# A change to a kernel

A Trainium2 kernel in Tile. Each change is traced through the code before it is run; then its result is given, and at the end why.

## The inputs

From the reference program:

~~~python
D_MODEL = 1024
BATCH = 1
SEQ = 512
DEPTH = 2
DEC_BATCH = 8
DEC_SEQ = 4
PAST_LEN = 4096
PAGE_SIZE = 128
N_MIXERS = 2
N_CONV_LAYERS = (DEPTH + 1) // 2
N_RET_LAYERS = DEPTH // 2
CONV_WIDTH = 3
N_HEADS = 4
QK_DIM = D_MODEL
HEAD_DK = QK_DIM // N_HEADS
V_DIM = 2 * D_MODEL
HEAD_DV = V_DIM // N_HEADS
RET_IN = 2 * QK_DIM + 2 * V_DIM
CHUNK = 128
D_FF = -(-8 * D_MODEL // (3 * 256)) * 256
RMS_EPS = 1e-6
GN_EPS = 1e-6
ROPE_BASE = 10000.0
kernel_name = "hybrid_shortconv_retention_decode_step"
_drawn_inputs = setup_inputs
def setup_inputs(seed: int = 0) -> dict:
    key = jax.random.key(seed)
    ks = jax.random.split(key, 16)
    nrm = jax.random.normal
    D = D_MODEL
    return {
        "x_prompt": nrm(ks[0], (BATCH, SEQ, D), jnp.float32),
        "x_sample": nrm(ks[1], (DEC_BATCH, DEC_SEQ, D), jnp.float32),
        "state_conv": nrm(ks[2], (N_CONV_LAYERS, DEC_BATCH, CONV_WIDTH - 1, D), jnp.float32),
        "state_ret": 0.5 * nrm(ks[3], (N_RET_LAYERS, DEC_BATCH, N_HEADS, HEAD_DK, HEAD_DV), jnp.float32),
        "norm_mix": 1.0 + 0.02 * nrm(ks[4], (DEPTH, D), jnp.float32),
        "norm_ffn": 1.0 + 0.02 * nrm(ks[5], (DEPTH, D), jnp.float32),
        "conv_w_in": nrm(ks[6], (N_CONV_LAYERS, D, 3 * D), jnp.float32) * D ** -0.5,
        "conv_w": nrm(ks[7], (N_CONV_LAYERS, CONV_WIDTH, D), jnp.float32) * CONV_WIDTH ** -0.5,
        "conv_w_out": nrm(ks[8], (N_CONV_LAYERS, D, D), jnp.float32) * D ** -0.5,
        "ret_w_in": nrm(ks[9], (N_RET_LAYERS, D, RET_IN), jnp.float32) * D ** -0.5,
        "ret_gn": 1.0 + 0.02 * nrm(ks[10], (N_RET_LAYERS, V_DIM), jnp.float32),
        "ret_w_out": nrm(ks[11], (N_RET_LAYERS, V_DIM, D), jnp.float32) * V_DIM ** -0.5,
        "ffn_w_gate": nrm(ks[12], (DEPTH, D, D_FF), jnp.float32) * D ** -0.5,
        "ffn_w_up": nrm(ks[13], (DEPTH, D, D_FF), jnp.float32) * D ** -0.5,
        "ffn_w_down": nrm(ks[14], (DEPTH, D_FF, D), jnp.float32) * D_FF ** -0.5,
        "final_norm": 1.0 + 0.02 * nrm(ks[15], (D,), jnp.float32),
    }
def setup_inputs(seed=0):
    import zlib
    import numpy as np
    out = dict(_drawn_inputs(seed))
    spreads = {}
    factors = {'norm_ffn': 3.157, 'ret_gn': 7.439, 'final_norm': 2.848}
    for name, (base, spread) in spreads.items():
        noise = np.random.default_rng([zlib.crc32(name.encode()), seed]).standard_normal(out[name].shape)
        drawn = base * np.exp(spread * noise) if base else spread * noise
        out[name] = __import__('jax').numpy.asarray(drawn.astype(out[name].dtype))
    for name, factor in factors.items():
        out[name] = (out[name] * factor).astype(out[name].dtype)
    return out
~~~

## The kernel

This version passes the check below. Parts that the changes do not touch are left out, as marked.

~~~python
from contextlib import ExitStack
import concourse.bass as bass
import concourse.tile as tile
from concourse import mybir
from concourse._compat import with_exitstack
F32 = mybir.dt.float32
F32R = mybir.dt.float32r
AF = mybir.ActivationFunctionType
ALU = mybir.AluOpType
P = 128
D = 1024
KT = D // P
SEQ = 512
NB = 8
DS = 4
NS = NB * DS
T = SEQ + NS
HT = T // 2
NH = 4
DV = 512
# ... lines 21 to 23 left out
KP = KT // 2
# ... lines 25 to 29 left out
LATE = 3
# ... lines 31 to 38 left out
def hybrid_decode_kernel(ctx: ExitStack, tc: tile.TileContext, a: dict, o: dict):
    nc = tc.nc
    const = ctx.enter_context(tc.tile_pool(name="const", bufs=1))
    resid = ctx.enter_context(tc.tile_pool(name="resid", bufs=1))
    wts = ctx.enter_context(tc.tile_pool(name="wts", bufs=3))
    uid = [0]
    def nm(s):
        uid[0] += 1
        return f"{s}_{uid[0]}"
    ps = ctx.enter_context(tc.tile_pool(name="ps", bufs=2, space=bass.MemoryType.PSUM))
    kinds, at = ["m"], [0]
    def wide(kind):
        kinds[0], at[0] = kind, 0
    def psum():
        kind = kinds[0][at[0] % len(kinds[0])]
        at[0] += 1
        if kind == "s":
            return [bank(), bank()]
        return ps.tile([P, 2, 512], F32, tag="mm", name=nm("mm"), bufs=2)
    def bank():
        return ps.tile([P, 512], F32, tag="sm", name=nm("sm"), bufs=4)
    def half(pt, hf):
        return pt[hf] if isinstance(pt, list) else pt[:, hf, :]
    def each(fn, pt, *aps):
        if isinstance(pt, list):
            for hf in range(2):
                fn(pt[hf][:, :HT], *[ap[:, hf, :] for ap in aps])
        else:
            fn(pt[:, :, :HT], *aps)
# ... lines 68 to 74 left out
    ones = const.tile([P, P], F32, tag="ones", name="ones")
    nc.vector.memset(ones, 1.0)
# ... lines 77 to 88 left out
    x = [resid.tile([P, T], F32, tag=f"x{k}", name=f"x{k}") for k in range(KT)]
    xh = [resid.tile([P, T], F32R, tag=f"xh{k}", name=f"xh{k}") for k in range(KT)]
    xl = [resid.tile([P, T], F32R, tag=f"xl{k}", name=f"xl{k}") for k in range(KT)]
    sqacc = resid.tile([P, T], F32, tag="sqacc", name="sqacc")
    sqlast = resid.tile([P, T], F32, tag="sqlast", name="sqlast")
    R = resid.tile([P, 2, HT], F32, tag="R", name="R")
# ... lines 95 to 98 left out
    def load_piece(src, n, parts=False, sw=None, keep=None, adding=False):
        if sw is None:
            w = wts.tile([P, n], F32, tag="w", name=nm("w"))
            wh, wl = parts2(n)
        else:
            w = sw.tile([P, n], F32, tag="w2", name=nm("w2"))
            wh, wl = parts2(n, sw, ("h2", "l2"))
        def load(c=slice(0, n), queue=nc.sync):
            last_load[0] = queue.dma_start(w[:, c], src[:, c])
        def parted(c=slice(0, n)):
            if adding:
                return split_adding(wh, wl, w, src)
            return split(wh[:, c], wl[:, c], w[:, c])
        if keep is not None:
            keep.append(w)
        if parts:
            return wh, wl, load, parted
        load()
        parted()
        return wh, wl
    last_product = [None]
    def mm3(out, lh, ll, rh, rl, start, stop):
        nc.tensor.matmul(out, lh, rh, start=start, stop=False, skip_group_check=True)
        nc.tensor.matmul(out, lh, rl, start=False, stop=False, skip_group_check=True)
        last_product[0] = nc.tensor.matmul(out, ll, rh, start=False, stop=stop, skip_group_check=True)
    def project(pt, wh, wl, off, ah, al, first=True, last=True, ks=None, hfs=(0, 1), weave=iter(())):
        ks = list(ks or range(len(ah)))
        for k in ks:
            c = slice(off + k * P, off + (k + 1) * P)
            for i, (w, act) in enumerate(((wh, ah), (wh, al), (wl, ah))):
                for hf in hfs:
                    last_product[0] = nc.tensor.matmul(
                        half(pt, hf)[:, :HT],
                        w[:, c],
                        act[k][:, hf * HT : (hf + 1) * HT],
                        start=(first and k == ks[0] and i == 0),
                        stop=(last and k == ks[-1] and i == 2),
                    )
            next(weave, None)
# ... lines 138 to 140 left out
    def split(dh, dl, src):
        h = nc.scalar.activation(dh, src, AF.Copy)
        last_low[0] = nc.vector.tensor_sub(dl, src, dh.bitcast(F32))
        return h
    def split_adding(dh, dl, w, src):
        nc.scalar.activation(dh, w, AF.Copy)
        nc.scalar.activation(dl, dh.bitcast(F32), AF.Copy, scale=-1.0)
        nc.gpsimd.dma_start(dl, src, accum_op=ALU.add)
    def split_x(kt, gain, c=slice(0, T)):
        h = nc.scalar.activation(xh[kt][:, c], x[kt][:, c], AF.Copy, scale=gain)
# ... lines 151 to 155 left out
    def square_sum(kt, pool, tag="sq", bufs=2, c=slice(0, T), first=0, last=KT - 1, add=None):
# ... lines 157 to 161 left out
        else:
            sq = pool.tile([P, T], F32, tag=tag, name=nm("sq"), bufs=bufs) if pool else sqlast
# ... lines 164 to 172 left out
    def rms_scale(sample=False, pt=None, rest=4):
        n = 6 if sample else 5
        pt = pt or psum()
        ms = half(pt, 0)[:, 496:502]
        cols = [slice(tt * P, (tt + 1) * P) for tt in range(4)] + [slice(T - P, T), slice(SEQ, T)]
        for tt in range(n):
            lhs = sqacc[:, cols[tt]]
            if tt == 5:
                lhs = sqlast[:, :P]
                nc.vector.tensor_copy(
                    lhs.rearrange("p (g c) -> p g c", c=NS),
                    sqacc[:, SEQ:].unsqueeze(1).to_broadcast([P, P // NS, NS]),
# ... lines 185 to 189 left out
        for _ in range(rest):
            yield
        for tt, hf, at, lo, hi in (
            (0, 0, 0, 0, P), (1, 0, P, 0, P), (2, 0, 2 * P, 0, HT - 2 * P),
            (2, 1, 0, HT - 2 * P, P), (3, 1, 3 * P - HT, 0, P), (4, 1, SEQ - HT, P - NS, P),
        ):
            spread(half(pt, hf)[:, at : at + hi - lo], tt, lo, hi)
        each(lambda p, r: nc.scalar.activation(r, p, AF.Copy), pt, R)
# ... lines 198 to 201 left out
    def residual(kt, pt):
        def add(p, xk):
            last_residual[0] = nc.vector.tensor_add(xk, xk, p)
        each(add, pt, halves(x[kt]))
    wide("mmss")
    with ExitStack() as c0:
        low = c0.enter_context(tc.tile_pool(name="cv0", bufs=1, reuse_waits="tile"))
        one = c0.enter_context(tc.tile_pool(name="cv1", bufs=1, reuse_waits="tile"))
        tp = c0.enter_context(tc.tile_pool(name="cv", bufs=2, reuse_waits="tile"))
        high = c0.enter_context(tc.tile_pool(name="cv2", bufs=1, side="right", reuse_waits="tile"))
        fs = one.tile([P, KT, NB, 6], F32, tag="fs", name="fs")
        cs = one.tile([P, KT, 18], F32, tag="cs", name="cs")
        R2 = one.tile([P, 2, HT], F32, tag="R2", name="R2")
        st = one.tile([P, KT, NB, 2], F32, tag="st", name="st")
        yhh = low.tile([P, KT, T], F32R, tag="yh", name="yh")
        yll = high.tile([P, KT, T], F32R, tag="yl", name="yl")
        yh, yl = [[t[:, k, :] for k in range(KT)] for t in (yhh, yll)]
        def start():
            pieces = [load_piece(a["cvin"][j], KT * P, parts=True) for j in range(3)]
            parts = [slice(0, P), slice(P, KP * P), slice(KP * P, KT * P)]
            nc.sync.dma_start(x[0], a["xT"][0])
            nc.scalar.dma_start(vec, a["vec"])
            pieces[0][2](parts[0])
            pieces[1][2](parts[0], nc.scalar)
            queued = last_load[0]
# ... lines 227 to 233 stand in the diff
            steps = [lambda c=slice(hf * HT, (hf + 1) * HT): split_x(0, g_mix(0, 0), c) for hf in range(2)]
            steps[1:1] = [lambda: pieces[0][3](parts[0])]
            steps += [lambda p=p: p[3](parts[0]) for p in pieces[1:]]
            for kt in range(1, KT):
                steps.append(lambda kt=kt: split_x(kt, g_mix(0, kt)))
                nc.sync.dma_start(x[kt], a["xT"][kt])
                if kt in (1, 3):
                    for p in pieces:
                        p[2](parts[1 + kt // 3])
                        steps.append(lambda p=p, kt=kt: p[3](parts[1 + kt // 3]))
# ... lines 244 to 253 left out
            pts = [psum() for _ in range(3)]
            for kt in range(KT):
                for p, pt in zip(pieces, pts):
                    project(pt, p[0], p[1], 0, xh, xl, kt == 0, kt == KT - 1, ks=[kt])
            return pts
        def products(f, weave=iter(())):
            pts = []
            for j in range(3):
                wh, wl = load_piece(a["cvin"][3 * f + j], KT * P)
                pt = psum()
                project(pt, wh, wl, 0, xh, xl, weave=weave)
                pts.append(pt)
            return pts
        def scaled(f, pts, raw=None):
            out = []
            for i, r in enumerate((R, R2)):
                d = raw[i] if raw else tp.tile([P, 2, HT], F32, tag=f"bc{i}", name=nm("bc"))
                if raw:
                    nc.vector.tensor_mul(d, d, r)
                else:
                    each(lambda p, di, ri: nc.vector.tensor_mul(di, p, ri), pts[i], d, r)
                out.append(d)
            return out
        def mix(f, pts, raw=None):
            bR, cR = scaled(f, pts, raw)
            ph = pts[2]
            u = tp.tile([P, 2 + T], F32, tag="u", name=nm("u"))
            nc.gpsimd.memset(u[:, 0:2], 0.0)
            each(lambda p, ui, ci: nc.vector.tensor_mul(ui, ci, p), ph, halves(u[:, 2:]), cR)
            nc.gpsimd.tensor_copy(
                fs[:, f, :, 2:6], u[:, 2 + SEQ :].rearrange("p (b s) -> p b s", b=NB)
            )
            y = tp.tile([P, T], F32, tag="y", name=nm("y"))
            ys = y[:, SEQ:].rearrange("p (b s) -> p b s", b=NB)
            nc.scalar.activation(y[:, :SEQ], u[:, 0:SEQ], AF.Copy, scale=w_cv(0, f))
            nc.vector.tensor_scalar_mul(ys, fs[:, f, :, 0:4], w_cv(0, f))
            for j in (1, 2):
                nc.vector.scalar_tensor_tensor(
                    y[:, :SEQ], u[:, j : j + SEQ], w_cv(j, f), y[:, :SEQ], op0=ALU.mult, op1=ALU.add
# ... lines 293 to 296 left out
            nc.gpsimd.tensor_copy(cs[:, f, 0:2], u[:, SEQ : SEQ + 2])
# ... lines 298 to 300 left out
            by = tp.tile([P, T], F32, tag="by", name=nm("by"))
            nc.vector.tensor_mul(by, y, bR.rearrange("p a b -> p (a b)"))
            split(yh[f], yl[f], by)
        steps = rms_scale()
        pts = [start()]
        raw = []
        for i in range(2):
            d = tp.tile([P, 2, HT], F32, tag=f"bc{i}", name=nm("bc"))
            each(lambda p, di: nc.scalar.activation(di, p, AF.Copy), pts[0][i], d)
            raw.append(d)
        pts.append(products(1, steps))
        nc.vector.tensor_mul(R2, R, R)
        mix(0, pts[0], raw)
        mix(1, pts[1])
# ... lines 315 to 318 left out
        for n in PAIRED[0]:
            wh, wl = load_piece(a["cvout"][n], KT * P)
            pt = psum()
            project(pt, wh, wl, 0, yh, yl)
            residual(n, pt)
# ... lines 324 to 332 left out
    def mixed(wh, wl, w, src):
        n = KP * P
        nc.scalar.activation(wh, w, AF.Copy)
        nc.vector.tensor_sub(wl[:, :n], w[:, :n], wh[:, :n].bitcast(F32))
        nc.scalar.activation(wl[:, n:], wh[:, n:].bitcast(F32), AF.Copy, scale=-1.0)
        nc.gpsimd.dma_start(wl[:, n:], src[:, n:], accum_op=ALU.add)
    def weights7(src1, src2, sw):
# ... lines 340 to 353 left out
        p2 = parts2(2 * n, sw, ("h2", "l2"))
        split(*p2, w2)
        p3 = parts2(2 * n)
        mixed(*p3, w3, src2)
        p4 = parts2(n, sw, ("h4", "l4"))
        split(*p4, w4)
        def part(p, at):
            return [t[:, at * n : (at + 1) * n] for t in p]
        return {
            1: part(p1, 0), 2: part(p1, 1), 6: part(p2, 0), 5: part(p2, 1),
            7: part(p3, 0), 4: part(p3, 1), 3: part(p4, 0),
        }
    OPERAND = {1: 0, 5: 1, 2: 2, 3: 3, 7: 4, 6: 5, 4: 6}
    class Job:
# ... lines 368 to 373 left out
        def product(self, out, which, first):
            wh, wl = self.w[which]
            at, n = OPERAND[which], len(self.oh)
            for k in range(n):
                c = slice(k * P, (k + 1) * P)
                for i, (w, b) in enumerate(((wh, self.oh), (wh, self.ol), (wl, self.oh))):
                    last = nc.tensor.matmul(
                        out, w[:, c], b[k][:, at, :],
# ... lines 382 to 384 left out
                if which not in (5, 6, 2):
                    with tc.issue_after(last.ins):
                        next(self.weave, None)
        def begin(self):
            self.a = bank()[:, :HT]
            self.product(self.a, 1, True)
            self.take("u1", self.a)
        def middle(self):
            for which in (5, 6) if self.lead else (6, 5):
                if which == 6:
                    self.product(self.a, 6, False)
                    self.take("u2", self.a)
                else:
                    self.c = bank()[:, :HT]
# ... lines 399 to 425 left out
    def summed(dst, finish):
        def take(what, src):
            d = dst()
            at = {"1": d[:, 0, :HT], "2": d[:, 0, HT:], "3": d[:, 1, HT:]}
# ... lines 430 to 436 left out
    def ffn(layer, next_gain):
        with ExitStack() as c1:
            tp = c1.enter_context(tc.tile_pool(name=f"ff{layer}", bufs=4, reuse_waits="tile"))
            sw = c1.enter_context(tc.tile_pool(name=f"sw{layer}", bufs=1, reuse_waits="tile"))
            fp = c1.enter_context(tc.tile_pool(name=f"ffp{layer}", bufs=2, reuse_waits="tile"))
            one = c1.enter_context(tc.tile_pool(name=f"ffo{layer}", bufs=1, reuse_waits="tile"))
            lp = c1.enter_context(tc.tile_pool(name=f"ffl{layer}", bufs=1, reuse_waits="tile"))
# ... lines 444 to 458 left out
            def operand(kt):
# ... lines 460 to 464 left out
                nc.scalar.activation(where, halves(x[kt]), AF.Copy, scale=g_ffn(layer, kt))
                return (operands_left if kt < KP else operands_rest)(f, oh[k], ol[k])
            def gate_up(m):
                made = {}
                def tile2(tag):
                    if tag not in made:
                        made[tag] = tp.tile([P, 2, T], F32, tag="gu", name=nm(tag))
                    return made[tag]
                def gate(what, src):
                    g = tile2("g")
                    r = R.rearrange("p a b -> p (a b)").unsqueeze(1).to_broadcast([P, 2, T])
                    if what == "c21":
                        nc.scalar.activation(g[:, 1, :HT], src, AF.Copy)
                    elif what == "c12":
                        nc.vector.tensor_mul(g, g, r)
                        nc.scalar.activation(g, g, AF.Silu)
                        nc.vector.tensor_mul(g, g, r)
                def up(what, src):
                    g, u = tile2("g"), tile2("u")
                    if what == "c21":
                        nc.vector.tensor_mul(u[:, 1, :HT], src, g[:, 1, :HT])
                    elif what == "c22":
                        nc.vector.tensor_mul(u[:, 1, HT:], u[:, 1, HT:], g[:, 1, HT:])
# ... lines 488 to 500 left out
            def group_weights(n, ms, spare=False):
                c = slice(ms[0] * P, (ms[-1] + 1) * P)
# ... lines 503 to 508 left out
            def down(ms, order):
# ... lines 510 to 514 left out
                for n in order[:lead]:
                    ahead[n] = group_weights(n, ms), psum()
                    project(ahead[n][1], *ahead[n][0], 0, ah, al, last=False, ks=older)
                for n in order:
                    if n in ahead:
                        (wh, wl), pt = ahead[n]
                        project(pt, wh, wl, 0, ah, al, first=False, ks=(g - 1, 2 * g - 1))
                    else:
                        wh, wl = group_weights(n, ms, ms[-1] < HJ - 1 and n % 2 == 1)
                        pt = psum()
                        project(pt, wh, wl, 0, ah, al)
                    residual(n, pt)
                    if ms[-1] == HJ - 1:
                        if next_gain is not None and n % KP not in held:
                            split_x(n, next_gain(n))
                        square_sum(n, tp, "gu", 4, first=order[0], last=made_in[-1])
                if next_gain is not None and ms[-1] == HJ - 1:
                    for n in order:
# ... lines 533 to 537 left out
            for kt in PAIRED[layer]:
                made = operand(kt)
                with ExitStack() as held:
                    if kt == KT - 1:
                        held.enter_context(tc.issue_after(made.ins))
                        held.enter_context(tc.issue_after(last_low[0].ins))
# ... lines 544 to 550 left out
            steps = rms_scale(rest=9)
# ... lines 552 to 559 left out
    def final(ms, acts, group_weights, fp, tp):
        ah, al = acts
        ws = [group_weights(n, ms) for n in range(KT - LATE, KT)]
        sums = {}
        def products(hf):
            c = slice(hf * HT, (hf + 1) * HT)
            for n in range(KT - LATE, KT):
                wh, wl = ws[n - KT + LATE]
                pt = [None, None]
                pt[hf] = bank()
                project(pt, wh, wl, 0, ah, al, hfs=(hf,))
                nc.vector.tensor_add(x[n][:, c], x[n][:, c], half(pt, hf)[:, :HT])
                square_sum(n, tp, "gu", 4, c=c, add=nc.vector)
                yield
        def gained(hf):
            c = slice(hf * HT, (hf + 1) * HT)
            y = [fp.tile([P, 4, HT], F32, tag="f", name=nm("ya")), tp.tile([P, 4, HT], F32, tag="gu", name=nm("yb"))]
            for kt in range(KT):
                with tc.issue_after(last_square[0].ins) if hf and kt == KT - 2 else ExitStack():
                    nc.scalar.activation(y[kt // 4][:, kt % 4, :], x[kt][:, c], AF.Copy, scale=g_fin(kt))
            return y
        def scale(hf):
            pt = bank()
            mq = pt[:, 496:499]
            for i, at in enumerate((0, P, HT - P)):
                cols = slice(hf * HT + at, hf * HT + at + P)
# ... lines 586 to 589 left out
            for i, (lo, hi) in enumerate(((0, P), (0, P), (3 * P - HT, P))):
                last_spread[0] = spread(pt[:, i * P : i * P + hi - lo], i, lo, hi)
            sums[hf] = pt[:, :HT]
        def out(hf, y, w):
            yy = y[w // 2][:, w % 2 * 2 : w % 2 * 2 + 2, :]
            if w == 0:
                with tc.issue_after(last_square[0].ins):
                    nc.scalar.activation(R[:, hf, :], sums[hf], AF.Copy)
                for i in range(2):
                    nc.gpsimd.tensor_tensor(yy[:, i, :], yy[:, i, :], R[:, hf, :], op=ALU.mult)
            else:
                nc.vector.tensor_mul(yy, yy, sums[hf].unsqueeze(1).to_broadcast([P, 2, HT]))
# ... lines 602 to 604 left out
        def idle(n, ins):
            with tc.issue_after(ins):
                wm = bank()
                for _ in range(n):
                    last_spread[0] = nc.tensor.matmul(wm[:, :P], ones, ones, start=True, stop=True)
# ... lines 610 to 619 left out
        rest = scale(1)
        with tc.issue_after(last_spread[0].ins):
            next(rest)
        idle(5, last_sum[1].ins)
        y1 = gained(1)
        out(0, y0, 2)
        out(0, y0, 3)
        drain(rest)
        for w in range(4):
            out(1, y1, w)
    ffn(0, lambda kt: g_mix(1, kt))
# ... lines 631 to 636 stand in the diff
        qm = one.tile([P, 2, 4, 2, 8], F32, tag="qm", name="qm")
        scp = one.tile([P, P], F32R, tag="scp", name="scp")
        nc.gpsimd.memset(scp.bitcast(F32), 0.0)
        nc.gpsimd.memset(qm, 0.0)
        places = one.tile([NS, 4, P], F32R, tag="places", name="places")
        with tc.issue_after(last_residual[0].ins):
            nc.vector.tensor_copy(places, cb[:NS, 800 : 800 + 4 * P].rearrange("p (w c) -> p w c", w=4))
        sum4 = one.tile([P, NS], F32R, tag="sum4", name="sum4")
        part4 = one.tile([P, 2, NS], F32, tag="part4", name="part4")
        for i in range(2):
            nc.vector.tensor_add(
                part4[:, i, :], ident[:, 2 * i * NS : (2 * i + 1) * NS], ident[:, (2 * i + 1) * NS : (2 * i + 2) * NS]
            )
        nc.vector.tensor_add(sum4, part4[:, 0, :], part4[:, 1, :])
        xs = one.tile([P, KT, NS], F32, tag="xs", name="xs")
        for kt in range(KT):
            nc.vector.tensor_scalar_mul(xs[:, kt, :], x[kt][:, SEQ:], g_mix(1, kt))
        def grouped(t):
            return t.rearrange("p (g c) -> p g c", g=4)
        def placed(out, hi, lo, w):
            nc.tensor.matmul(out, places[:, 2 * w, :], hi, start=True, stop=False)
            nc.tensor.matmul(out, places[:, 2 * w + 1, :], lo, start=False, stop=True)
        cos, sin = sqacc, sqlast
        def token_tiles(tt):
# ... lines 661 to 671 stand in the diff
            steps = rms_scale(True, [bank(), bank()])
            ws = [load_piece(a["rtqk"][0, 2 + dt], KT * P) for dt in range(2)]
            pts = [psum() for _ in ws]
            for part in (MADE[:KP], MADE[KP:]):
                for (wh, wl), pt in zip(ws, pts):
                    first = part[0] == MADE[0]
                    project(pt, wh, wl, 0, xh, xl, first, not first, ks=part, weave=iter(()) if first else steps)
            qw, qpt = load_piece(a["rtqk"][0, 0], KT * P), [bank(), bank()]
            project(qpt, *qw, 0, xh, xl, weave=steps)
            drain(steps)
            for i, t in enumerate((cos, sin)):
                nc.sync.dma_start(t, a["rope"][i])
            for which in (1, 0):
                qk_scale(st, which)
                for dt in range(2 if which else 1):
                    qk_rotate(st, which, dt, pts[dt] if which else qpt)
        def qk_scale(st, which):
            gi = halves(st["gt"][:, which, :])
            nc.vector.tensor_mul(gi, gi, R)
        def qk_project(h, st, which, dt, inside=None):
            wh, wl = load_piece(a["rtqk"][h, which * 2 + dt], KT * P)
            pt = [bank(), bank()] if inside else psum()
            if inside:
                project(pt, wh, wl, 0, xh, xl, last=False, ks=range(KP))
                inside()
                project(pt, wh, wl, 0, xh, xl, first=False, ks=range(KP, KT))
            else:
                project(pt, wh, wl, 0, xh, xl)
            qk_rotate(st, which, dt, pt)
        def qk_rotate(st, which, dt, pt):
            r = st["rot"][which]
            each(
                lambda p, ri, gi: nc.vector.tensor_mul(ri, p, gi), pt, halves(r[:, dt, :]), halves(st["gt"][:, which, :])
            )
# ... lines 706 to 712 stand in the diff
            nc.vector.tensor_mul(r[:, 1, :], r[:, 1, :], cos)
            nc.vector.tensor_sub(r[:, 0, :], r[:, 0, :], t0)
# ... lines 715 to 722 stand in the diff
            pv = [bank() for _ in range(4)]
            pvs = psum()
            raw = []
            for c in range(4):
                wh, wl = load_piece(a["rtv"][h, c], 2 * DV, keep=raw)
                for k2 in range(2):
                    kt = 2 * c + k2
                    cw = slice(k2 * DV, (k2 + 1) * DV)
                    for tt in range(4):
# ... lines 732 to 735 left out
                if c % 2:
                    for g in range(4):
                        kt = 2 * c - 2 + g
                        nc.tensor.matmul(
                            pvs[g * NS : (g + 1) * NS, 0, :], xs[:, kt, :],
                            raw[kt // 2][:, kt % 2 * DV : (kt % 2 + 1) * DV],
                            start=(c == 1), stop=(c == 3), skip_group_check=True,
                        )
                if c == 1:
                    qk_split(h, st, 1)
                    qk_split(h, st, 0)
                    sample_scores(h, st)
                    for dt in range(2):
                        qsrc = st["rot"][0][:, dt, SEQ:].rearrange("p (g r s) -> p g r s", g=4, r=2)
                        for r in range(2):
                            nc.vector.tensor_scalar_mul(
# ... lines 752 to 765 stand in the diff
            for tt in range(4):
                nc.scalar.activation(vh[:, tt, :], pv[tt], AF.Copy, scale=rN[:, tt : tt + 1])
                nc.vector.scalar_tensor_tensor(
                    vl[:, tt, :], pv[tt], rN[:, tt : tt + 1], vh[:, tt, :].bitcast(F32),
                    op0=ALU.mult, op1=ALU.subtract,
                )
            st["v"] = (vh, vl, v2)
        def keys(h, st):
            krot = st["rot"][1]
            pt = psum()
# ... lines 776 to 784 left out
            pt = psum()
            for dt in range(2):
                nc.tensor.transpose(pt[:NS, 0, token_tiles(dt)], krot[:, dt, SEQ:], ident)
            k2 = tp.tile([NS, 2, 2 * P], F32R, tag="vs", name=nm("k2"), bufs=1)
            split(k2[:, 0, :], k2[:, 1, :], pt[:NS, 0, : 2 * P])
            st["kn"] = (knh, knl, k2)
        def state(h, st, c):
            knh, knl, k2 = st["kn"]
            vh, vl, v2 = st["v"]
            if c == 0:
                st["state"] = [bank(), bank()]
                st["mid"] = [
                    tp.tile([P, 2, DV], F32R, tag=t, name=nm("mid"), bufs=1) for t in ("rot0", "mid")
                ]
            for dt, pt in enumerate(st["state"]):
                for jt in (2 * c, 2 * c + 1):
                    at = slice((jt % 2) * 256 + dt * P, (jt % 2) * 256 + (dt + 1) * P)
                    mm3(
                        pt, knh[:, jt // 2, at], knl[:, jt // 2, at],
                        vh[:, jt, :], vl[:, jt, :], jt == 0, jt % 2 == 1,
                    )
            for dt, pt in enumerate(st["state"]):
                if c == 0:
                    split(st["mid"][0][:, dt, :], st["mid"][1][:, dt, :], pt)
                else:
                    so = tp.tile([P, DV], F32, tag="yn", name=nm("so"), bufs=2)
                    nc.scalar.activation(so, pt, AF.Copy)
                    nc.sync.dma_start(o["retp"][h, dt], so)
        def sample_operands(h, st):
            k2, v2 = st["kn"][2], st["v"][2]
            pt = psum()
            placed(pt[:, 0, :], *v2, 0)
            placed(pt[:, 1, : 2 * P], k2[:, 0, :], k2[:, 1, :], 1)
            vs = tp.tile([P, DV], F32R, tag="vs", name=nm("vs"), bufs=1)
            nc.scalar.activation(vs, pt[:, 0, :], AF.Copy)
# ... lines 820 to 823 left out
        def gate_project(h, st, n, inside=None):
            if n == 0:
                st["gate"] = tp.tile([P, 4, T], F32, tag="gate", name=nm("gate"), bufs=1)
            wh, wl = load_piece(a["rtg"][h, n], KT * P)
            pt = [bank(), bank()] if inside else psum()
            if inside:
                project(pt, wh, wl, 0, xh, xl, last=False, ks=range(KP))
                inside()
                project(pt, wh, wl, 0, xh, xl, first=False, ks=range(KP, KT))
            else:
                project(pt, wh, wl, 0, xh, xl)
            g = halves(st["gate"][:, n, :])
            each(lambda p, gi, r: nc.vector.tensor_mul(gi, p, r), pt, g, R)
            nc.scalar.activation(g, g, AF.Silu)
            nc.scalar.activation(g, g, AF.Copy, scale=g_ret(h * 4 + n))
        def scores(h, st, c):
# ... lines 840 to 843 left out
            pt = bank()
            cs = slice(c * 256, (c + 1) * 256)
            for i in range(2):
                js = token_tiles(2 * c + i)
                for dt in range(2):
                    mm3(
                        pt[:, i * 256 : (i + 1) * 256], kh[:, dt, js], kl[:, dt, js],
                        qh[:, dt, cs], ql[:, dt, cs], dt == 0, dt == 1,
                    )
            sf = tp.tile([P, 384], F32, tag="rt0", name=nm("sf"), bufs=1)
# ... lines 854 to 867 stand in the diff
            vh, vl, _ = st["v"]
            qh, ql = st["q"]
            mh, ml = st["mid"]
            c = it // 2
            pt = bank()
            ts_ = token_tiles(it)
            for dt in range(2 * c):
                mm3(pt, qh[:, dt, ts_], ql[:, dt, ts_], mh[:, dt, :], ml[:, dt, :], dt == 0, False)
            for jt in range(2 * c, it + 1):
                at = token_tiles((it % 2) if jt % 2 == 0 else 2)
                mm3(
                    pt, st["sh"][:, c, at], st["sl"][:, c, at], vh[:, jt, :], vl[:, jt, :], jt == 0, jt == it,
                )
            return pt
        def gated(h, st, yn, it, pt=None):
            pt = bank() if pt is None else pt
            for n in range(4):
                last_product[0] = nc.tensor.transpose(pt[:, token_tiles(n)], yn[:, token_tiles(n)], ident)
            if it < 4:
                gs = st["gate"][:, :, token_tiles(it)]
                nc.vector.tensor_mul(gs, gs, pt.rearrange("p (n t) -> p n t", n=4))
            else:
                gs = st["gate"][:, :, SEQ:].rearrange("p n (g c) -> p n g c", g=4)
                ys = pt.rearrange("p (n g c) -> p n g c", n=4, g=4)[:, :, :, 0:8]
                nc.vector.tensor_mul(gs, gs, ys)
        def gated_pair(h, st, *pair):
            pt = psum()
            for i, (yn, it) in enumerate(pair):
                gated(h, st, yn, it, pt[:, i, :])
        def sample_scores(h, st):
            qrot, krot = st["rot"]
            pt = psum()
            for dt in range(2):
                nc.tensor.matmul(
                    pt[:NS, 0, :NS], krot[:, dt, SEQ:], qrot[:, dt, SEQ:], start=(dt == 0), stop=(dt == 1)
                )
            ss = tp.tile([NS, NS], F32, tag="ss", name=nm("ss"), bufs=1)
            nc.vector.tensor_mul(ss, pt[:NS, 0, :NS], mask_s[:NS])
            s2 = tp.tile([NS, 2, NS], F32R, tag="s2", name=nm("s2"), bufs=1)
            split(s2[:, 0, :], s2[:, 1, :], ss)
            placed(pt[:, 1, :NS], s2[:, 0, :], s2[:, 1, :], 1)
            nc.scalar.activation(grouped(scp)[:, :, 0:8], grouped(pt[:, 1, :NS]), AF.Copy)
        rets_in = a["rets"].rearrange("(g r) h d p v -> r h d p g v", r=2)
        rets_out = o["rets"].rearrange("(g r) h d p v -> r h d p g v", r=2)
        def states_load(h, st, i):
            r, dt = RD[i]
            S = st["S"][i] = sp.tile([P, 4, DV], F32, tag="S", name=nm("S"))
            nc.sync.dma_start(S, rets_in[r, h, dt])
        def sample_outputs(h, st, i):
            r, dt = RD[i]
            if i == 0:
                st["po"] = bank()
                nc.tensor.matmul(st["po"], scp, st["vs"], start=True, stop=False, skip_group_check=True)
            for g in range(4):
                last_product[0] = nc.tensor.matmul(
                    st["po"][32 * g : 32 * g + 8, :], qm[:, dt, g, r, :], st["S"][i][:, g, :],
                    start=False, stop=(i == 3), skip_group_check=True,
                )
        def states_update(h, st, i):
            r, dt = RD[i]
            S, vs, kns = st["S"][i], st["vs"], st["kns"]
            pus = [psum() for _ in range(2)]
            with tc.issue_after(last_product[0].ins):
                for g in range(4):
                    gs = slice(32 * g, 32 * g + 32)
                    nc.tensor.matmul(
                        pus[g // 2][:, g % 2, :], kns[gs, r, token_tiles(dt)], vs[gs, :], start=True, stop=True
                    )
            for w, pu in enumerate(pus):
                Si = S[:, 2 * w : 2 * w + 2, :]
                nc.vector.scalar_tensor_tensor(Si, Si, _gamma(h) ** 4, pu, op0=ALU.mult, op1=ALU.add)
            nc.sync.dma_start(rets_out[r, h, dt], S)
        def out_project(h, st, rest=None):
            yhh = vp.tile([P, 4, T], F32R, tag="vyh", name=nm("yh"), bufs=1)
# ... lines 942 to 968 stand in the diff
        qk_project(0, st, 0, 1)
        for h in range(NH):
            more = h + 1 < NH
            value(h, st)
            st["S"] = {}
            for i in range(3):
                states_load(h, st, i)
            gate_project(h, st, 0)
            sample_operands(h, st)
# ... lines 978 to 982 left out
            if more:
                gate_project(h, st, 2)
                gate_project(h, st, 3)
            sample_outputs(h, st, 0)
            states_update(h, st, 0)
            states_load(h, st, 3)
            yn0 = normalized(inner(h, st, 0))
            sample_outputs(h, st, 1)
# ... lines 991 to 998 stand in the diff
                with tc.issue_after(last_product[0].ins):
                    qk_project(h + 1, nxt, 1, 0)
                with tc.issue_after(last_product[0].ins):
                    gated_pair(h, st, (yn0, 0), (yn1, 1))
                sample_outputs(h, st, 3)
                p3 = inner(h, st, 3)
                yn2 = normalized(p2)
                yns = normalized(st["po"])
                states_update(h, st, 2)
                def inside():
                    states_update(h, st, 3)
                    gated(h, st, yn2, 2)
                qk_project(h + 1, nxt, 1, 1, inside)
                yn3 = normalized(p3)
                gated_pair(h, st, (yns, 4), (yn3, 3))
                qk_project(h + 1, nxt, 0, 0)
# ... lines 1015 to 1033 stand in the diff
    half = P
    inv = np.power(np.float32(10000.0), -np.arange(half, dtype=np.float32) / np.float32(half)).astype(np.float32)
    pos = np.concatenate([np.arange(SEQ), np.tile(PAST + np.arange(DS), NB)]).astype(np.float32)
    ang = (inv[:, None] * pos[None, :]).astype(np.float32).astype(np.float64)
    rope = np.stack([np.cos(ang), np.sin(ang)]).astype(np.float32)
    tp, ts = np.arange(SEQ), np.tile(np.arange(DS), NB)
    gtab = np.zeros((NH, 2, T))
    for h in range(NH):
        g = _gamma(h)
        gtab[h, 0] = np.concatenate([g ** (tp - (SEQ - 1.0)), g ** (ts - (DS - 1.0))])
        gtab[h, 1] = np.concatenate([g ** (SEQ - 1.0 - tp), g ** (DS - 1.0 - ts)]) / 16.0
    gtab = np.ascontiguousarray(np.broadcast_to(gtab[:, None], (NH, P, 2, T))).astype(np.float32)
# ... lines 1046 to 1048 left out
    n = np.arange(NS)
    cb[:NS, 512:544] = (n[:, None] // DS == n[None] // DS) & (n[:, None] <= n[None])
# ... lines 1051 to 1054 left out
    for w, at in enumerate(((0, 2), (1,), (0, 1), (2,))):
        cb[:NS, 800 + w * P : 800 + (w + 1) * P] = here & np.isin(place, at)
# ... lines 1057 to 1059 left out
def kernel(**inputs):
# ... lines 1061 to 1065 left out
    w = {k: np.asarray(v) for k, v in inputs.items()}
# ... lines 1067 to 1069 left out
    def tiles(v):
        return v.reshape(-1, P).T
    xs = np.concatenate([w["x_prompt"].reshape(SEQ, D), w["x_sample"].reshape(NS, D)])
# ... lines 1073 to 1089 left out
    rtv = rin[:, 2048:4096].reshape(4, 2, P, NH, DV).transpose(3, 0, 2, 1, 4).reshape(NH, 4, P, 2 * DV)
    rtg = pieces(rin[:, 4096:6144], KT).reshape(NH, 4, P, D)
    rout = np.stack(
        [pieces(w["ret_w_out"][0][h * DV : (h + 1) * DV], 4) for h in range(NH)]
# ... lines 1094 to 1101 left out
    st = w["state_conv"][0].reshape(NB, 2, KT, P).transpose(3, 2, 0, 1)
    rets = w["state_ret"][0].reshape(NB, NH, 2, P, DV)
    ins = {
        "xT": xs.T.reshape(KT, P, T), "vec": vec, "cb": cb, "st": st, "cvin": cvin,
        "cvout": pieces(w["conv_w_out"][0], KT), "ffgu": gu, "ffdn": dn, "rope": rope, "gtab": gtab,
        "rtqk": np.concatenate([q, k], axis=1), "rtv": rtv, "rtg": rtg, "rtout": rout, "rets": rets,
    }
    outs = {
        "yT": (2, P, KT, HT), "conv": (P, KT, 18), "retp": (NH, 2, P, DV), "rets": (NB, NH, 2, P, DV),
# ... lines 1111 to 1114 left out
    for name, v in ins.items():
# ... lines 1116 to 1118 left out
    for name, shape in outs.items():
# ... lines 1120 to 1124 left out
    y = got["yT"].transpose(0, 3, 2, 1).reshape(T, D)
    conv = got["conv"].transpose(2, 1, 0).reshape(18, D)
    retp = got["retp"].reshape(1, 1, NH, 256, DV)
    rets_o = got["rets"].reshape(1, NB, NH, 256, DV)
    return (
        np.ascontiguousarray(y[:SEQ]).reshape(1, SEQ, D),
        np.ascontiguousarray(y[SEQ:]).reshape(NB, DS, D),
# ... lines 1132 to 1136 left out
~~~

## The check

Each version is built for the chip and then run in the instruction-level simulator with its race detector on. The run must end, and the outputs must be finite and agree with the reference within bounds. A version can fail by a data race, a semaphore race, a deadlock, NaN or inf, wrong values, a read of memory that it has not written, or a refusal by the build. The simulator fills memory that was never written with NaN and refuses most reads of bytes that still belong to an earlier tile. Tile gives a tile its slot at its first write; tiles of one tag take their slots in the order in which the code first writes them, while other ready work may be reordered; a deadlock over slots is found when the kernel is built.

## Change 1, to the kernel above

~~~diff
--- before.py
+++ after.py
@@ -227,7 +227,7 @@
             pieces[2][2](parts[0])
             with tc.issue_after(queued.ins):
                 warm = one.tile([P, 1], F32, tag="warm", name="warm")
-                nc.scalar.activation(warm, ones[:, 0:1], AF.Copy)
+                nc.scalar.activation(warm, ones[:, 0:1], AF.Silu)
             wm = bank()
             for _ in range(WARM):
                 nc.tensor.matmul(wm[:, :P], ones, ones, start=True, stop=True)
@@ -631,6 +631,7 @@
     with ExitStack() as c2:
         wide("m")
         vp = c2.enter_context(tc.tile_pool(name="rtv", bufs=1, reuse_waits="tile"))
+        ep = c2.enter_context(tc.tile_pool(name="rte", bufs=1, reuse_waits="tile"))
         tp = c2.enter_context(tc.tile_pool(name="rt", bufs=2, reuse_waits="tile"))
         one = c2.enter_context(tc.tile_pool(name="rt1", bufs=1, reuse_waits="tile"))
         sp = c2.enter_context(tc.tile_pool(name="st", bufs=3, reuse_waits="tile"))
@@ -661,11 +662,11 @@
             return slice(tt * P, (tt + 1) * P)
         def qk_start(h):
             st = {}
-            gt = tp.tile([P, 2, T], F32, tag="gt", name=nm("gt"), bufs=1)
+            gt = ep.tile([P, 2, T], F32, tag="gt", name=nm("gt"), bufs=1)
             nc.sync.dma_start(gt, a["gtab"][h])
             st["gt"] = gt
             st["rot"] = [
-                tp.tile([P, 2, T], F32, tag=f"rot{w}", name=nm("rot"), bufs=1) for w in range(2)
+                pool.tile([P, 2, T], F32, tag=f"rot{w}", name=nm("rot"), bufs=1) for w, pool in enumerate((tp, ep))
             ]
             return st
         def qk_first(st):
@@ -706,7 +707,7 @@
             if dt == 0:
                 return
             t0 = tp.tile([P, T], F32, tag="rt0", name=nm("rt0"), bufs=1)
-            t1 = tp.tile([P, T], F32, tag="rt1", name=nm("rt1"), bufs=1)
+            t1 = ep.tile([P, T], F32, tag="rt1", name=nm("rt1"), bufs=1)
             nc.vector.tensor_mul(t1, r[:, 0, :], sin)
             nc.vector.tensor_mul(r[:, 0, :], r[:, 0, :], cos)
             nc.vector.tensor_mul(t0, r[:, 1, :], sin)
@@ -715,8 +716,9 @@
             nc.vector.tensor_add(r[:, 1, :], r[:, 1, :], t1)
         def qk_split(h, st, which):
             r = st["rot"][which]
-            th = tp.tile([P, 2, SEQ], F32R, tag=f"qkh{which}", name=nm("qkh"), bufs=1)
-            tl = tp.tile([P, 2, SEQ], F32R, tag=f"qkl{which}", name=nm("qkl"), bufs=1)
+            pool = ep if which else tp
+            th = pool.tile([P, 2, SEQ], F32R, tag=f"qkh{which}", name=nm("qkh"), bufs=1)
+            tl = pool.tile([P, 2, SEQ], F32R, tag=f"qkl{which}", name=nm("qkl"), bufs=1)
             split(th, tl, r[:, :, :SEQ])
             st["qk"[which]] = (th, tl)
         def value(h, st):
@@ -752,14 +754,14 @@
                                 qm[:, dt, :, r, 4 * r : 4 * r + 4], qsrc[:, :, r, :], _gamma(h) ** 4
                             )
                     keys(h, st)
-            v4 = tp.tile([P, 2, DV], F32R, tag="rot1", name=nm("v4"), bufs=1)
+            v4 = ep.tile([P, 2, DV], F32R, tag="rot1", name=nm("v4"), bufs=1)
             nc.scalar.activation(v4[:, 0, :], pvs[:, 0, :], AF.Copy, scale=rN[:, 5:6])
             nc.vector.scalar_tensor_tensor(
                 v4[:, 1, :], pvs[:, 0, :], rN[:, 5:6], v4[:, 0, :].bitcast(F32), op0=ALU.mult, op1=ALU.subtract
             )
             for i in range(2):
                 nc.tensor.matmul(pvs[:NS, 1, :], sum4, v4[:, i, :], start=(i == 0), stop=(i == 1))
-            v2 = [tp.tile([NS, DV], F32R, tag=f"rt{i}", name=nm("v2"), bufs=1) for i in range(2)]
+            v2 = [pool.tile([NS, DV], F32R, tag=f"rt{i}", name=nm("v2"), bufs=1) for i, pool in enumerate((tp, ep))]
             split(*v2, pvs[:NS, 1, :])
             vh = vp.tile([P, 4, DV], F32R, tag="vyh", name=nm("vh"), bufs=1)
             vl = vp.tile([P, 4, DV], F32R, tag="vyl", name=nm("vl"), bufs=1)
@@ -854,14 +856,15 @@
             nc.vector.tensor_mul(sf[:, :256], pt[:, :256], mask_p[:, :256])
             nc.vector.tensor_mul(sf[:, 256:], pt[:, 384:], mask_p[:, :P])
             split(st["sh"][:, c, :], st["sl"][:, c, :], sf)
-        def normalized(src, tag="yn"):
+        def normalized(src, yn=None):
             bst = tp.tile([P, 6], F32, tag="bst", name=nm("bst"))
             mv = tp.tile([P, 2], F32, tag="mv", name=nm("mv"))
             rs = tp.tile([P, 1], F32, tag="rs", name=nm("rs"))
             nc.vector.bn_stats(bst, src)
             nc.vector.bn_aggr(mv, bst)
             rsqrt(rs, mv[:, 1:2], 1)
-            yn = tp.tile([P, DV], F32, tag=tag, name=nm("yn"), bufs=2 if tag == "yn" else 1)
+            if yn is None:
+                yn = tp.tile([P, DV], F32, tag="yn", name=nm("yn"), bufs=2)
             nc.vector.tensor_scalar(yn, src, mv[:, 0:1], rs, op0=ALU.subtract, op1=ALU.mult)
             return yn
         def inner(h, st, it):
@@ -942,27 +945,37 @@
             yll = vp.tile([P, 4, T], F32R, tag="vyl", name=nm("yl"), bufs=1)
             yh = [yhh[:, n, :] for n in range(4)]
             yl = [yll[:, n, :] for n in range(4)]
+            cut = 2 * P
             def split_gated(c):
                 for n in range(4):
                     split(yh[n][:, c], yl[n][:, c], st["gate"][:, n, c])
-            split_gated(slice(0, HT if rest else T))
+            def part(pt, w, n, c):
+                for k in range(4):
+                    at = slice((n % 2 * 4 + k) * P, (n % 2 * 4 + k + 1) * P)
+                    mm3(
+                        pt[:, : c.stop - c.start], w[0][:, at], w[1][:, at], yh[k][:, c], yl[k][:, c], k == 0, k == 3
+                    )
+            order = (0, 1, 4, 5, 2, 3, 6, 7)
+            ws, parts = {}, {}
+            split_gated(slice(0, cut if rest else T))
             wide("m" if rest else "mms")
-            for n2 in (0, 2, 1, 3):
-                wh, wl = load_piece(a["rtout"][h, n2], 2 * 4 * P, adding=rest is not None and n2 > 0)
-                pts = []
-                for n in range(2):
-                    pts.append(psum())
-                    if n2 == 0 and rest:
-                        rest[n]()
-                        project(pts[n], wh, wl, n * 4 * P, yh, yl, hfs=(0,))
-                    else:
-                        project(pts[n], wh, wl, n * 4 * P, yh, yl)
-                        residual(2 * n2 + n, pts[n])
-                if n2 == 0 and rest:
-                    split_gated(slice(HT, T))
-                    for n in range(2):
-                        project(pts[n], wh, wl, n * 4 * P, yh, yl, hfs=(1,))
-                        residual(n, pts[n])
+            for i, n in enumerate(order):
+                if i % 2 == 0:
+                    ws[n // 2] = load_piece(a["rtout"][h, n // 2], 2 * 4 * P, adding=rest is not None and n > 0)
+                if rest and i < 3:
+                    parts[n] = psum() if i < 2 else [bank(), bank()]
+                    part(half(parts[n], 0), ws[n // 2], n, slice(0, cut))
+                    if i == 2:
+                        rest()
+                        split_gated(slice(cut, T))
+                        for m, pt in parts.items():
+                            part(half(pt, 1), ws[m // 2], m, slice(cut, T))
+                            for c, b in ((slice(0, cut), 0), (slice(cut, T), 1)):
+                                nc.vector.tensor_add(x[m][:, c], x[m][:, c], half(pt, b)[:, : c.stop - c.start])
+                    continue
+                pt = psum()
+                project(pt, *ws[n // 2], n % 2 * 4 * P, yh, yl)
+                residual(n, pt)
             wide("m")
         st = qk_start(0)
         qk_first(st)
@@ -991,8 +1004,8 @@
             yn1 = normalized(inner(h, st, 1))
             states_update(h, st, 1)
             sample_outputs(h, st, 2)
-            p2 = inner(h, st, 2)
             if more:
+                p2 = inner(h, st, 2)
                 nxt = qk_start(h + 1)
                 for which in (1, 0):
                     qk_scale(nxt, which)
@@ -1015,19 +1028,20 @@
                 qk_project(h + 1, nxt, 0, 1)
                 out_project(h, st)
             else:
-                yn2 = normalized(p2, "gt")
                 gate_project(h, st, 2, lambda: states_update(h, st, 2))
                 def inside():
                     sample_outputs(h, st, 3)
                     states_update(h, st, 3)
                 gate_project(h, st, 3, inside)
-                yns = normalized(st["po"], "rot1")
+                p2, p3 = inner(h, st, 2), inner(h, st, 3)
+                free = sp.tile([P, 4, DV], F32, tag="S", name=nm("yn"))
+                yns, yn2 = normalized(st["po"], free[:, 0, :]), normalized(p2, free[:, 1, :])
                 gated_pair(h, st, (yn0, 0), (yn1, 1))
-                gated(h, st, yn2, 2)
-                p3 = inner(h, st, 3)
-                gated(h, st, yns, 4)
                 yn3 = normalized(p3)
-                out_project(h, st, [lambda: None, lambda: gated(h, st, yn3, 3)])
+                def rest():
+                    gated_pair(h, st, (yns, 4), (yn2, 2))
+                    gated(h, st, yn3, 3)
+                out_project(h, st, rest)
             st = nxt
     ffn(1, None)
 def _tables(np):
~~~

### Trace

1. The hunks, in order.
- `warm`: `AF.Copy` becomes `AF.Silu` on a [P, 1] tile.
- New SBUF pool `ep`, one buffer per tag, opened between `vp` and `tp`.
- `qk_start`: tag "gt" and tag "rot1" move from `tp` to `ep`.
- `qk_rotate`: tag "rt1" moves to `ep`.
- `qk_split`: tags "qkh1", "qkl1" move to `ep`.
- `value`: `v4` ("rot1") and `v2[1]` ("rt1") follow to `ep`.
- `normalized`: takes an optional destination instead of a tag.
- `out_project`: token split at 256 instead of 272, new helper `part`, order (0, 1, 4, 5, 2, 3, 6, 7), three early products in the last head; PSUM tags "mm" and "sm".
- Main loop: `p2` moves into the `more` branch.
- Last head: `free` from `sp` tag "S", new places for `p2`, `p3`, `yns`, `yn2`; one `rest` function that runs inside `out_project`.

2. `warm`: `nc.scalar.activation(warm, ones[:, 0:1], AF.Silu)`. The input is written by `nc.vector.memset(ones, 1.0)`. The operand is in SBUF and ScalarE evaluates Silu, which the kernel also uses on `g`. The value is not seen read in the printed lines. This closes.

3. The move to `ep`. Does a reader look for a tile under an old name? Readers use `st["gt"]`, `st["rot"]`, `st["qk"[which]]` and `st["v"]`, all Python handles, so the pool does not matter to them. `zip` is not used; `enumerate((tp, ep))` gives `rot0` to `tp` and `rot1` to `ep`, and `v2` gives "rt0" to `tp` and "rt1" to `ep`. The "mid" tile with tag "rot0" stays in `tp` next to `rot0`; `v4` with tag "rot1" goes to `ep` next to `rot1`. So the pairs that shared a slot still share one. Each moved tag has bufs=1 in both pools, so the printed bytes are moved, not added. Whether an omitted line still asks `tp` for one of these tags cannot be seen, and no total can be formed.

4. `normalized(src, yn=None)`. The calls left are `normalized(x)`, and two with slices `free[:, 0, :]` and `free[:, 1, :]`, each [P, 512], equal to the PSUM source shape. The old string arguments "gt" and "rot1" are gone from the calls. `if yn is None` covers the rest. Closes.

5. `free`, tag "S", three slots. In the last head the loads are S0, S1, S2, then S3 after `states_update(h, st, 0)`, then `free` as the fifth. Before the first write of `free`, code order has run `states_update` for 0, 1, 2 and 3. S1's last accessor is the DMA out of update 1, which does not depend on `free`. A slot comes free. Readers of `free` are the transposes of planes 0 and 1, both fully written by `normalized`; planes 2 and 3 are not read. Closes.

6. "sm" banks in the last head (4 slots).
- `st["po"]` is live from `sample_outputs(h, st, 0)`.
- `gate_project(h, st, 2, ...)` holds two banks: 3 live. They end at the multiplication by `R`.
- `gate_project(h, st, 3, inside)`: two again, with `po`: 3 live.
- `p2, p3`: with `po`, 3 live. `normalized` ends `po`, `p2`, then `p3`.
Never above four here. Removing the old `p2` before the branch lowers the count: with it, `po`, `p2` and a gate pair made four. Closes.

7. "yn" tag, two slots. `yn0`, `yn1`, then `yn3`. `gated_pair(h, st, (yn0, 0), (yn1, 1))` stands before `yn3 = normalized(p3)`, and it is the last reader of `yn0`. Its "mm" tile is evacuated by the two `tensor_mul` into `gs`. Closes.

8. `part`, shapes and flags. With `cut = 256`, the first part has 256 columns and the second 544 − 256 = 288, both within one 512-column bank. For n=4: `ws[2]`, `n % 2 * 4 + k` = 0..3; for n=1: 4..7 of eight blocks, inside `2 * 4 * P`. Each product has `start` at k=0 of the first matmul and `stop` at k=3 of the third. The Trainium skill's PSUM page says a first matmul clears bits over its 2 KiB bank; `half(pt, 0)` and `half(pt, 1)` are different banks, so the second part's start does not disturb the first. Data for columns 0:256 come from `it` 0 and 1, gated before `out_project`. Columns 256:544 need `it` 2, 3 and 4. Right in values, if it runs.

9. "mm" tiles in `out_project` of the last head. `wide("m" if rest else "mms")` sets kinds to "m", so each `psum()` returns `ps.tile([P, 2, 512], F32, tag="mm", ..., bufs=2)`: two slots.
- i=0, n=0: `parts[0] = psum()`, first written by `part(half(parts[0], 0), ...)`. Slot one.
- i=1, n=1: `parts[1] = psum()`, written likewise. Slot two.
- i=2, n=4: `[bank(), bank()]`, tag "sm", two of four; the first is written. No "mm" slot.
- then `rest()` is called, with `parts[0]` and `parts[1]` both unfinished.

10. What does `rest` allocate? `gated_pair(h, st, (yns, 4), (yn2, 2))` begins `pt = psum()`. `kinds` is still "m", so this is a third "mm" tile. Its first write is the transpose `nc.tensor.transpose(pt[:, token_tiles(n)], yn[...], ident)`. It needs a slot that `parts[0]` or `parts[1]` gives back.

11. Can either come back earlier? Their remaining accessors stand after `rest()`: `part(half(pt, 1), ws[m // 2], m, slice(cut, T))` and the `tensor_add` into `x[m]` for both halves. A slot belongs to the whole two-bank tile, so finishing half 0 does not release it. The second part reads `yh[k][:, 256:544]`, written by `split_gated(slice(cut, T))`, which reads `st["gate"][:, n, 256:544]`. Those columns are written by the gated multiplications: `it` = 2 covers 256:384 and `it` = 4 covers 512:544, both from the waiting third "mm" tile.

12. So the cycle is: transpose of the pair waits for a slot of `parts[0]` or `parts[1]`; both wait for their half 1 matmuls; these wait for `yh`/`yl` columns from 256; these wait for the gate columns that the pair produces. Could reordering escape it? Tiles of one tag are first written in code order, so the pair's tile cannot go ahead of `parts[0]` and `parts[1]`, and the data dependence holds on any order. More pieces of "mm" do not exist: `bufs=2`.

13. `gated(h, st, yn3, 3)` in `rest` uses `bank()`: two for `parts[2]` plus one, three of four, so that one is not part of the cycle. The other heads pass `rest` as None: each `psum()` is followed by its `residual`, with no tile held open.

14. The old last head held `pts[0]` and `pts[1]` in the two "mm" slots too, but there `rest[1]` was `gated(h, st, yn3, 3)`, which takes a bank; no third "mm" tile was asked for. The new `gated_pair` inside `rest` is the difference.

15. Ranking. The slot cycle of steps 9 to 12 is certain on every schedule, and it arises when the scheduler places the last head, at build. The unseen tags in step 3 could at most concern space, and nothing printed points to an overrun. The forecast is a deadlock over the "mm" PSUM slots.

Verdict before the run: it deadlocks (chance of passing: 4 in 100).

### Result

The version deadlocked.

~~~text
DeadlockException: Deadlock detected!
Tile wh_1299_11238 (needed by I-11241, InstActivation from kernel.py::146) is waiting for a slot of tag 'wh' of pool 'wts' (bufs=3); all of that tag's slots are held by wh_1281_11033, wh_1286_11065, wh_1294_11179.
Tile w_1329_11436 (needed by I-11440, InstDMACopy from kernel.py::344) is waiting for a slot of tag 'w' of pool 'wts' (bufs=3); all of that tag's slots are held by w_1298_11237, w_1315_11391, w_1316_11392.
Tile mm_1290_11085 (needed by I-11086, InstMatmult from kernel.py::888) is waiting for a slot of tag 'mm' of pool 'ps' (bufs=2); all of that tag's slots are held by mm_1283_11038, mm_1284_11051.
If the tiles on a line above must be live at the same time, raise bufs= for their tag or give some of them another tag.
  line 1135, in kernel: with _tile.TileContext(nc) as tc:
~~~

## Trying a fix

Steps 9 to 12 found this fault: mm_1290_11085, needed by I-11086 at line 888, is the pair's tile in `rest`, and mm_1283_11038 and mm_1284_11051 are `parts[0]` and `parts[1]`. The repair must gate `yns` and `yn2` without a third "mm" tile; "sm" banks are available.

~~~diff
--- before.py
+++ after.py
@@ -1040,5 +1040,6 @@
                 yn3 = normalized(p3)
                 def rest():
-                    gated_pair(h, st, (yns, 4), (yn2, 2))
+                    gated(h, st, yns, 4)
+                    gated(h, st, yn2, 2)
                     gated(h, st, yn3, 3)
                 out_project(h, st, rest)
~~~

`gated` without `pt` takes a bank. At `rest()` only `parts[4][0]` has been written among the open "sm" tiles, so three gated banks fit in four slots. `parts[4][1]` is written later and can take a slot after its gating multiplication. The "wh" and "w" waits on the other lines should then clear. The remaining risk is a space, race or value fault that the deadlock hid. Chance of passing: 88 in 100.

The patched version passed the check.

The run confirms that the patched version builds and gives right values in the simulator, though it was not run on a chip. The patch cures the fault. It gives up the pair's shared two-bank tile for `yns` and `yn2`, while the early products for n = 0, 1 and 4 stay. The run does not test the change's hunks one by one.

## Why change 1 failed

A slot returns only after the last use of its whole tile, so work that held tiles still wait for must not need another slot of a tag whose slots are all held by those tiles. This follows from the `bufs=2` of tag "mm" and from the build's message. Before the change, `rest[1]` was one `gated` call on a `bank()`. It stood after the first products into `pts[0]` and before the first write of `pts[1]`, and the samples and `yn2` had been gated before `out_project`.

On a chip. The build stops while the instructions are being ordered, so no program exists and nothing reaches a chip.

The trace in hindsight. The forecast was right, by the real cause: steps 9 to 12 decided it.

Step 6 is false where it says "with it, `po`, `p2` and a gate pair made four". In the old last head `yn2 = normalized(p2, "gt")` stood before `gate_project(h, st, 2, ...)`, so `p2` had its last reader by then and code order needed three: `po` and the pair. Step 13 counts one bank too many with "two for `parts[2]` plus one": a tile takes its slot at its first write, and the second bank of that pair, which is `parts[4]`, is first written after `rest()`. One of its banks is held when `gated(h, st, yn3, 3)` asks for one. The conclusion of step 13 stands.

Step 14 is loose where it sets `rest[1]` beside two held "mm" slots. In the old code `rest[1]()` stood before the first write of `pts[1]`, so only `pts[0]` held a slot by then in code order; both were held only afterwards, until their half 1 products and `residual`. It is still right that no third "mm" tile was asked for.

Step 3 left open the space and other users of the moved tags, because of left-out lines. The patched version keeps those moves and passes, which settles that doubt for the check; it also keeps `free`, the Silu warm-up and the 256-column cut.

To carry over. When a change calls a function between the first and last use of tiles held open, count by tag the tiles that function allocates against the free slots, and check whether the held tiles' remaining work needs that function's output.
